# A change to a kernel

A Trainium2 kernel in raw Bass. Each change is traced through the code before it is run; then its result is given, and at the end why.

## The inputs

From the reference program:

~~~python
D_MODEL = 1024
BATCH = 1
SEQ = 256
DEPTH = 2
DEC_BATCH = 8
DEC_SEQ = 4
PAST_LEN = 2048
PAGE_SIZE = 128
MIX_WIDTH = D_MODEL
CONV_WIDTH = MIX_WIDTH // 2
CONV_K = 3
DN_HEADS = 4
DN_HEAD_DIM = (MIX_WIDTH - CONV_WIDTH) // DN_HEADS
DN_WIDTH = DN_HEADS * DN_HEAD_DIM
DN_CONV_K = 4
DN_CHUNK = 64
D_FF = 2816
N_EXPERTS = 8
TOP_K = 2
D_EXPERT = D_FF // 2
N_DENSE = (DEPTH + 1) // 2
N_MOE = DEPTH // 2
DEEPNORM_ALPHA = (2.0 * DEPTH) ** 0.25
DEEPNORM_BETA = (8.0 * DEPTH) ** -0.25
LN_EPS = 1e-5
RMS_EPS = 1e-6
OFF_CB = 0
OFF_CC = OFF_CB + CONV_WIDTH
OFF_CH = OFF_CC + CONV_WIDTH
OFF_QKV = OFF_CH + CONV_WIDTH
OFF_Z = OFF_QKV + 3 * DN_WIDTH
OFF_BETA = OFF_Z + DN_WIDTH
OFF_A = OFF_BETA + DN_HEADS
P_TOTAL = OFF_A + DN_HEADS
kernel_name = 'hymba_conv_gdn_deepnorm_adaln_step'
F32 = jnp.float32
_drawn_inputs = setup_inputs
def setup_inputs(seed: int = 0) -> dict:
    key = jax.random.key(seed)
    ks = jax.random.split(key, 32)
    nrm = jax.random.normal
    d = D_MODEL
    dt = jnp.exp(jax.random.uniform(ks[10], (DEPTH, DN_HEADS), F32, np.log(1e-3), np.log(1e-1)))
    return {
        'x_prompt': nrm(ks[0], (BATCH, SEQ, d), F32),
        'x_sample': nrm(ks[1], (DEC_BATCH, DEC_SEQ, d), F32),
        'state_conv': nrm(ks[2], (DEPTH, DEC_BATCH, CONV_K - 1, CONV_WIDTH), F32),
        'state_dn_conv': nrm(ks[3], (DEPTH, DEC_BATCH, DN_CONV_K - 1, 3 * DN_WIDTH), F32),
        'state_dn': 0.1 * nrm(ks[4], (DEPTH, DEC_BATCH, DN_HEADS, DN_HEAD_DIM, DN_HEAD_DIM), F32),
        'c_prompt': nrm(ks[5], (BATCH, d), F32),
        'c_sample': nrm(ks[6], (DEC_BATCH, d), F32),
        'w_in': nrm(ks[7], (DEPTH, d, P_TOTAL), F32) * d ** -0.5,
        'conv_w': nrm(ks[8], (DEPTH, CONV_K, CONV_WIDTH), F32) * CONV_K ** -0.5,
        'dn_conv_w': nrm(ks[9], (DEPTH, DN_CONV_K, 3 * DN_WIDTH), F32) * DN_CONV_K ** -0.5,
        'a_log': jnp.log(jax.random.uniform(ks[11], (DEPTH, DN_HEADS), F32, 1.0, 16.0)),
        'dt_bias': dt + jnp.log(-jnp.expm1(-dt)),
        'dn_norm_w': 1.0 + 0.02 * nrm(ks[12], (DEPTH, DN_HEAD_DIM), F32),
        'w_out': nrm(ks[13], (DEPTH, MIX_WIDTH, d), F32) * MIX_WIDTH ** -0.5 * DEEPNORM_BETA,
        'w_ada': nrm(ks[14], (DEPTH, d, 6 * d), F32) * d ** -0.5 * 0.2,
        'b_ada': 0.02 * nrm(ks[15], (DEPTH, 6 * d), F32),
        'ln_g': 1.0 + 0.02 * nrm(ks[16], (DEPTH, 2, d), F32),
        'ln_b': 0.02 * nrm(ks[17], (DEPTH, 2, d), F32),
        'w_ff_gate': nrm(ks[18], (N_DENSE, d, D_FF), F32) * d ** -0.5,
        'w_ff_up': nrm(ks[19], (N_DENSE, d, D_FF), F32) * d ** -0.5,
        'w_ff_down': nrm(ks[20], (N_DENSE, D_FF, d), F32) * D_FF ** -0.5 * DEEPNORM_BETA,
        'w_router': nrm(ks[21], (N_MOE, d, N_EXPERTS), F32) * d ** -0.5,
        'b_router': 0.01 * nrm(ks[22], (N_MOE, N_EXPERTS), F32),
        'w_exp_gate': nrm(ks[23], (N_MOE, N_EXPERTS, d, D_EXPERT), F32) * d ** -0.5,
        'w_exp_up': nrm(ks[24], (N_MOE, N_EXPERTS, d, D_EXPERT), F32) * d ** -0.5,
        'w_exp_down': nrm(ks[25], (N_MOE, N_EXPERTS, D_EXPERT, d), F32) * D_EXPERT ** -0.5 * DEEPNORM_BETA,
    }
def setup_inputs(seed=0):
    import zlib
    import numpy as np
    out = dict(_drawn_inputs(seed))
    spreads = {}
    factors = {'dn_norm_w': 7.359, 'b_router': 4.078}
    for name, (base, spread) in spreads.items():
        noise = np.random.default_rng([zlib.crc32(name.encode()), seed]).standard_normal(out[name].shape)
        drawn = base * np.exp(spread * noise) if base else spread * noise
        out[name] = jnp.asarray(drawn.astype(out[name].dtype))
    for name, factor in factors.items():
        out[name] = (out[name] * factor).astype(out[name].dtype)
    return out
~~~

## The kernel

This version passes the check below. Parts that the changes do not touch are left out, as marked.

~~~python
from contextlib import ExitStack
import concourse.bass as bass
from concourse import mybir
F32 = mybir.dt.float32
F32R = mybir.dt.float32r
ALU = mybir.AluOpType
ACT = mybir.ActivationFunctionType
AX_X = mybir.AxisListType.X
P = 128
D = 1024
KT = D // P
NP_ = 256
# ... lines 13 to 15 left out
N = NP_ + NS
# ... lines 17 to 29 left out
NE = 8
DX = FF // 2
XT = DX // P
# ... lines 33 to 48 left out
GRP = {'A': (2, 3, [0, 1, 2, 3]), 'B': (6, 7, [4, 5, 6, 7])}
XCB = -(-DX // 256)
XUP = 2 * XCB
XD_K = [6, XT - 6]
XDB = D // 256
XB = XUP + 2 * XDB
XRAW = 8
XSPLIT = 4
TT = 96
NTT = N // TT
DENSE = 2
CAPS = [min(N, 2 * N // (r + 1)) for r in range(NE)]
CAPS = [c + c % 2 for c in CAPS]
# ... lines 62 to 74 stand in the diff
        SPREAD.append(P // _rest)
    else:
        SLOTS.append((_r, SLOT_OFF[_r], CAPS[_r]))
# ... lines 78 to 90 stand in the diff
        if r < DENSE:
            for b in range(XB):
                if b < XUP:
# ... lines 94 to 99 stand in the diff
                    out.append((r, b, 4, CHUNK[b // 4] * P))
# ... lines 101 to 103 left out
def columns(i, w_):
    step = 512 // SPREAD[i]
    return [(a, min(a + step, w_)) for a in range(0, w_, step)]
def boxes(i, w_):
    cs = columns(i, w_)
    wide = cs[0][1] - cs[0][0]
    last = cs[-1][1] - cs[-1][0]
    n_ = SLOTS[i][2]
    if last == wide:
        return [(n_ * len(cs), 0, wide)]
    return [(n_ * len(cs), 0, last), (n_ * (len(cs) - 1), last, wide)]
# ... lines 115 to 117 left out
def halves_of(n_):
    return sum(len(TILES[DENSE + x // 2]) for x in range(n_))
# ... lines 120 to 126 stand in the diff
FIRST3 = (7, 0)
def paired(l, c):
# ... lines 129 to 134 left out
    last = []
    def more_ada(n=1):
        for _ in range(n):
# ... lines 138 to 301 left out
Y_BANKS = {(0, 0): 3, (1, 0): 7, (2, 0): 5, (0, 1): 2, (1, 1): 0, (2, 1): 1}
Y_AT = {8: (0, 0), 9: (1, 0), 11: (2, 0), 12: (0, 1), 15: (1, 1), 16: (2, 1)}
Y_ROWS = [min(P, N - c * P) for c in range(3)]
# ... lines 305 to 366 left out
        elif s[0] in ('pt', 'wo') and s[3] == 0:
# ... lines 368 to 371 left out
DOWN_BANKS = ((0, 1), (7, 2))
UP_CB = FF // 256
UP_ROUNDS = UP_CB // 3
DOWN_K = [8, 8, 6]
# ... lines 376 to 416 left out
HOMES = [home_of(*x) for x in THREE]
# ... lines 418 to 442 left out
def rep(ap, at, n):
    a = ap.unsqueeze(at)
    shape = list(a.shape)
    shape[at] = n
    return a.broadcast_to(shape)
def program(nc, ins, outs, steps=None):
    steps = STEPS if steps is None else steps
    with ExitStack() as ctx:
# ... lines 451 to 453 left out
        def S(name):
            if name not in sems:
                sems[name] = ctx.enter_context(nc.semaphore(name))
            return sems[name]
        bank = [ctx.enter_context(nc.psum_tensor(f"bank{i}", [P, 512], F32)) for i in range(8)]
# ... lines 459 to 475 left out
        ident = sb("ident", [P, P])
# ... lines 477 to 504 left out
        def at(name, off, shape, dt=F32):
# ... lines 506 to 572 left out
        X = nc.alloc_sbuf_tensor_at("X", [P, NU, P], F32, offset=hi_at)
# ... lines 574 to 593 left out
        WTM = at("WTM", TT_O + KT * N + 2 * N, [P, 2, NS])
# ... lines 595 to 603 left out
        def at_m(name, off, shape, dt=F32):
            n = 1
            for x in shape[1:]:
                n *= x
            assert mask_at + 4 * (off + n) <= limit, (name, mask_at + 4 * (off + n) - limit)
            return nc.alloc_sbuf_tensor_at(name, shape, dt, offset=mask_at + 4 * off)
# ... lines 610 to 623 left out
        YSH = at_m("YSH", 2048, [P, 2, D], F32R)
        YSL = at_m("YSL", 4096, [P, 2, D], F32R)
# ... lines 626 to 628 left out
        hi_x = list(hi)
        for i in (2, 3):
            hi_x.append(at_m(f"hi{i}", o, [P, BLK], F32R)); o += BLK
        ST = at_m("ST", o, [P, len(SLOTS), N], F32R); o += len(SLOTS) * N
        UG = at_m("UG", o, [P, KT, NSLOT])
        GLB = at_m("GLB", o, [P, 2, D])
        ZO = at_m("ZO", o + 2 * D, [P, 3, D]); o += KT * NSLOT
        OH = at_m("OH", o, [TT, NTT, NSLOT], F32R)
# ... lines 637 to 643 left out
        HRX = nc.alloc_sbuf_tensor_at("HRX", [P, XT, WMAX], F32, offset=uh_at)
# ... lines 645 to 647 left out
        IOTA = at_m("IOTA", o, [TT, WMAX]); o += WMAX
        IDX = at_m("IDX", o, [P, NE]); o += NE
        PR = at_m("PR", o, [TT, NTT, NE]); o += NTT * NE
        EQ = at_m("EQ", o, [TT, NTT, NE]); o += NTT * NE
        SELP = at_m("SELP", o, [TT, 2 * NTT + 1, NE]); o += (2 * NTT + 1) * NE
        SEL = SELP[:, NTT:2 * NTT, :]
# ... lines 654 to 669 stand in the diff
        def x_raw(g):
            return raw_x[g % XRAW][:, 0:XG[g][2] * XG[g][3]]
        def turned(r, ci):
# ... lines 673 to 675 left out
            for f in range(0, CHUNK[ci], 2):
                n_f = min(2, CHUNK[ci] - f)
                out.append((slice(4 * ci + f, 4 * ci + f + n_f), slice(0, w_),
# ... lines 679 to 684 stand in the diff
            dve.tensor_tensor(lo_x[g % XRAW][:, 0:XG[g][2] * XG[g][3]], x_raw(g),
                              hi_x[g % XSPLIT][:, 0:XG[g][2] * XG[g][3]].bitcast(F32),
                              ALU.subtract).then_inc(S("x_lo_made"), 1)
        def walk(fn):
            fills = [0] * 8
            for i, s in enumerate(steps):
# ... lines 691 to 700 left out
        def _(sp):
# ... lines 702 to 714 left out
            def step(s, i, base):
# ... lines 716 to 760 left out
                elif k == 'ffn':
# ... lines 762 to 779 left out
                    for r in range(0, 2):
                        for b in range(6):
# ... lines 782 to 784 left out
                            sp.wait_ge(S(name), r * 6 + (v - 6))
                            src = wd[k0 * P:(k0 + kk) * P, bass.ds((r * 2 + b // 3) * 256, 256)]
                            sp.dma_start(dst(n + b, kk), src.rearrange("(k p) n -> p k n", p=P)).then_inc(
                                S(f"raw_full{(n + b) % RAW}"), 16)
                    for b in range(12):
# ... lines 790 to 800 stand in the diff
                        elif g < XRAW:
                            sp.wait_ge(S("x_added"), 4)
                        else:
                            sp.wait_ge(S("x_mm"), g - XRAW + 1)
# ... lines 805 to 824 left out
            def then(ins_):
                count[0] += 1
                ins_.then_inc(S("pool_step"), 1)
                pool.wait_ge(S("pool_step"), count[0])
# ... lines 829 to 895 left out
        def _(pe):
# ... lines 897 to 903 left out
            def tiles(base, b, t, m, kt, xh, xl, start=True, stop=True, nth=1, last=True):
                s_ = half_of(m)
                wh = hi[s_][:, 0:kt * 256].rearrange("p (k n) -> p k n", k=kt)
# ... lines 907 to 909 left out
                             xh[:, k, :], xl[:, k, :], start and k == 0, stop and k == kt - 1)
                return mm
            def x_tiles(b, t, g, xh, xl, start=True, stop=True):
                _, _, kk, w_ = XG[g]
                wh = hi_x[g % XSPLIT][:, 0:kk * w_].rearrange("p (k n) -> p k n", k=kk)
                wl = lo_x[g % XRAW][:, 0:kk * w_].rearrange("p (k n) -> p k n", k=kk)
                for k in range(kk):
                    mm = mm3(bank[b][:, 0:N], wh[:, k, t * P:t * P + P], wl[:, k, t * P:t * P + P],
                             xh[:, k, :], xl[:, k, :], start and k == 0, stop and k == kk - 1)
                return mm
            def slot_tiles(out, g, xh, xl, start, stop):
                _, _, kk, w_ = XG[g]
                wh = hi_x[g % XSPLIT][:, 0:kk * w_].rearrange("p (k n) -> p k n", k=kk)
                wl = lo_x[g % XRAW][:, 0:kk * w_].rearrange("p (k n) -> p k n", k=kk)
                for k in range(kk):
                    pe.matmul(out, xh[:, k, :], wh[:, k, :], start=start and k == 0, stop=False)
                    pe.matmul(out, xh[:, k, :], wl[:, k, :], start=False, stop=False)
                    mm = pe.matmul(out, xl[:, k, :], wh[:, k, :], start=False, stop=stop and k == kk - 1)
                return mm
            def rest_block(g):
                r, b, kk, w_ = XG[g]
# ... lines 931 to 933 left out
                pe.wait_ge(S(f"x_full{g % XRAW}"), 16 * (g // XRAW + 1))
# ... lines 935 to 948 left out
                else:
# ... lines 950 to 953 left out
                    if first and h == 0:
                        pe.wait_ge(S("y_scaled"), DENSE * XDB)
# ... lines 956 to 959 left out
                for k in range(kk):
                    for q, (c0, c1) in enumerate(columns(i, w_)):
# ... lines 962 to 967 stand in the diff
            def sum_part(x, src, first=False, last=False):
# ... lines 969 to 1012 left out
            def step(s, i, base):
# ... lines 1014 to 1410 left out
                elif k == 'moe':
# ... lines 1412 to 1426 left out
                    for q in range(QTR):
# ... lines 1428 to 1431 left out
                        for d in (2 * q, 2 * q + 1):
# ... lines 1433 to 1439 stand in the diff
                            pe.wait_ge(read[7], base[7] + 1)
# ... lines 1441 to 1443 left out
                    pe.wait_ge(S("logits_copied"), 1)
# ... lines 1445 to 1460 stand in the diff
                    turn_u(3)
                    for v, u in enumerate(UG_ORDER):
                        d, c0, c1 = u // 2, UG_CUT[u % 2], UG_CUT[u % 2 + 1]
                        if v == 0:
# ... lines 1465 to 1467 left out
                            pe.wait_ge(S("uth_made"), 3)
# ... lines 1469 to 1475 stand in the diff
                        if v >= 6:
# ... lines 1477 to 1488 left out
                    def slot_masks(i):
# ... lines 1490 to 1504 left out
                        if i == len(SLOTS) - 1:
                            for c in range(NTT):
                                mm = pe.matmul(bank[6 + i % 2][0:1 + NSEQ, N + 8:N + 8 + w_], seqs[0:TT, c // 2, :],
                                               OH[:, c, off:off + w_].bitcast(F32), start=(c == 0), stop=(c == NTT - 1))
# ... lines 1509 to 1514 stand in the diff
                            pe.wait_ge(S("dg_made"), 1)
                            for c in range(NTT):
                                mm = pe.matmul(bank[1][:, c * TT:c * TT + TT], ones[0:TT, :],
                                               DG[:, r, c, :], start=True, stop=True)
                            mm.then_inc(S("gb_summed"), 1)
                        rest_due(g)
                        pe.wait_ge(S("x_lo_made"), g + 1)
                        if g == 1:
                            pe.wait_ge(S("ug_read_act"), KT)
                            pe.wait_ge(S("ug_read_dve"), KT)
                        if b < XUP:
# ... lines 1526 to 1529 left out
                        else:
                            cb = (b - XUP) // 2
                            k0 = XD_K[0] * (b % 2)
                            if b < XUP + 2:
# ... lines 1534 to 1539 stand in the diff
                                mm = x_tiles(4 + 2 * (cb % 2) + t, t, g, XHH[:, k0:k0 + kk, :], XHL[:, k0:k0 + kk, :],
                                             b % 2 == 0, b % 2 == 1)
                        mm.then_inc(S("x_mm"), 1)
# ... lines 1543 to 1562 left out
                    def turn_rest(r, ci):
# ... lines 1564 to 1573 left out
                        for j, fs in enumerate(rest_tiles(i, ci)):
                            w_ = SLOTS[i][2] * len(fs)
                            mm = pe.transpose(bank[(0 if ci == 2 else 4) + j][:, 2 * P:2 * P + w_],
# ... lines 1577 to 1597 stand in the diff
                        pe.wait_ge(read[3], base[3] + j)
# ... lines 1599 to 1620 left out
                    for g in range(XFIRST[DENSE], NX):
                        r, b, kk, w_ = XG[g]
                        rs = r - DENSE
                        rest_due(g)
                        pe.wait_ge(S("x_lo_made"), g + 1)
                        if b == 0:
                            pe.wait_ge(S("ugl_made"), rs + 1)
                        if g == XFIRST[DENSE]:
# ... lines 1629 to 1631 left out
                            pe.wait_ge(S("y_scaled"), DENSE * XDB)
# ... lines 1633 to 1678 left out
        def _(act):
# ... lines 1680 to 1685 left out
            def hi_part(m):
                n, cols = SPLITS[m]
# ... lines 1688 to 1693 stand in the diff
                    act.wait_ge(S("x_mm"), g - XSPLIT + 1)
                act.activation(hi_x[q][:, 0:XG[g][2] * XG[g][3]], x_raw(g), ACT.Copy).then_inc(S("x_hi_made"), 1)
            def past_in(l):
                act.dma_start(SIN[0:24, 0:QT * P], ins['state_dn_conv'][l].rearrange("s k c -> (s k) c")).then_inc(S("past_loaded"), 16)
                act.dma_start(SIN[0:16, QT * P:], ins['state_conv'][l].rearrange("s k c -> (s k) c")).then_inc(S("past_loaded"), 16)
            def scale_x(ab):
                for d in range(KT):
                    op = act.activation(xT[:, d, :], xT[:, d, :], ACT.Identity, bias=ab[:, 1, d:d + 1],
                                        scale=ab[:, 0, d:d + 1])
# ... lines 1703 to 1713 left out
            def step(s, i, base):
# ... lines 1715 to 1954 left out
                elif k == 'ffn':
# ... lines 1956 to 1977 left out
                    for b in range(2 * UP_CB, FFN_BLOCKS):
# ... lines 1979 to 1984 left out
                        if x in (3, 6, 9):
                            q = x // 3 - 1
# ... lines 1987 to 1993 stand in the diff
                        v = slice(x // NTT * 512, x // NTT * 512 + 512)
# ... lines 1995 to 2001 stand in the diff
# ... lines 2002 to 2005 left out
                    for u in range(0, 2 * KT, 2):
                        v = UG_ORDER.index(u)
                        act.wait_ge(S("ug_full"), v + 1)
# ... lines 2009 to 2017 stand in the diff
                            act.wait_ge(S("gb_summed"), r + 1)
                            act.copy(GB[:, :], bank[1][:, 0:N]).then_inc(S("gb_made"), 1)
                        if b < XUP and b % 2 == 0:
                            act.wait_ge(S("x_mm"), g + 1)
# ... lines 2022 to 2024 left out
                        elif b < XUP:
                            act.wait_ge(S("xhf_made"), r * XCB + (j + 1))
                            act.activation(XHH[:, 2 * j:2 * j + n_t, :], XHF[:, 0:n_t, :], ACT.Copy).then_inc(S("xhh_made"), 1)
# ... lines 2028 to 2118 left out
        def _(dve):
            count = [0]
            count_u = [0]
            def then(ins_):
                count[0] += 1
                ins_.then_inc(S("dve_step"), 1)
                dve.wait_ge(S("dve_step"), count[0])
# ... lines 2126 to 2181 left out
            def step(s, i, base):
# ... lines 2183 to 2600 left out
                elif k == 'ffn':
# ... lines 2602 to 2628 left out
                    for cb in range(4):
# ... lines 2630 to 2640 left out
                        for t in range(2):
# ... lines 2642 to 2644 left out
                            if (cb, t) == (3, 0):
                                last.then_inc(S("x_added"), 1)
                        last.then_inc(S(f"down_read{cb % 2}"), 1)
                    dve.wait_ge(S("down_read1"), 3)
                    dve.nop().then_inc(S("x_added"), 1)
                elif k == 'moe':
# ... lines 2651 to 2657 stand in the diff
                    def first_of(src, top, dst):
                        then(dve.tensor_tensor(EQ[:, :, :], src, rep(top, 2, NE), ALU.is_equal))
                        then(dve.tensor_tensor(EQ[:, :, :], EQ[:, :, :], rep(IDX[0:TT, :], 1, NTT), ALU.mult))
# ... lines 2661 to 2672 stand in the diff
                        dve.tensor_tensor(UTL[:, x % NTT, v], bank[x][0:TT, :], UTH[:, x % NTT, v].bitcast(F32),
# ... lines 2674 to 2680 stand in the diff
                    then(dve.tensor_reduce(NLE[:, :], RNX[:, :, :], AX_X, ALU.add))
# ... lines 2682 to 2687 left out
                    def onehot(r):
                        dve.tensor_tensor(OH[:, :, SLOT_OFF[r]:SLOT_OFF[r] + CAPS[r]], rep(IOTA[:, 0:CAPS[r]], 1, NTT),
                                          rep(POSR[:, :, r], 2, CAPS[r]), ALU.is_equal).then_inc(S("onehot_made"), 1)
# ... lines 2691 to 2693 left out
                    onehot(DENSE + 1)
# ... lines 2695 to 2707 stand in the diff
                        then(dve.tensor_reduce(top, PR[:, :, :], AX_X, ALU.add))
# ... lines 2709 to 2715 stand in the diff
                        op.then_inc(S("dg_made"), 1)
                    dve.wait_ge(S("x_scaled"), 2 * l + 2)
                    dve.wait_ge(S("u_split"), QTR * (l + 1))
                    for u in range(1, 2 * KT, 2):
                        v = UG_ORDER.index(u)
                        dve.wait_ge(S("ug_full"), v + 1)
# ... lines 2722 to 2736 stand in the diff
                            dve.wait_ge(S("x_mm"), g + 1)
# ... lines 2738 to 2744 left out
                            dve.nop().then_inc(S("xhf_made"), 1)
                            dve.wait_ge(S("xhh_made"), r * XCB + (j + 1))
                            dve.tensor_tensor(XHL[:, 2 * j:2 * j + n_t, :], XHF[:, 0:n_t, :],
                                              XHH[:, 2 * j:2 * j + n_t, :].bitcast(F32), ALU.subtract).then_inc(S("xh_split"), 1)
# ... lines 2749 to 2872 left out
~~~

## The check

Each version is built for the chip and then run in the instruction-level simulator with its race detector on. The run must end, and the outputs must be finite and agree with the reference within bounds. A version can fail by a data race, a semaphore race, a deadlock, NaN or inf, wrong values, a read of memory that it has not written, or a refusal by the build. The simulator fills memory that was never written with NaN and refuses most reads of bytes that still belong to an earlier tile.

## Change 1, to the kernel above

~~~diff
--- before.py
+++ after.py
@@ -62,13 +62,24 @@
 SLOTS = []
 SLOT_OFF = {}
 SPREAD = []
+WMAX = max(CAPS[DENSE:])
+SHARED = NE
+TAIL = P // 4
+SHARED_FROM = {DENSE: P + TAIL, DENSE + 1: P}
+assert 2 * N - 3 * (SHARED_FROM[DENSE] + 1) <= SHARED_FROM[DENSE + 1]
+for _r in SHARED_FROM:
+    assert CAPS[_r] - SHARED_FROM[_r] <= TAIL
+    CAPS[_r] = SHARED_FROM[_r]
 for _r in range(DENSE, NE):
+    if _r == NE - 1:
+        SLOT_OFF[SHARED] = sum(w_ for _, _, w_ in SLOTS)
+        SHARED_SLOT = len(SLOTS)
+        SLOTS.append((SHARED, SLOT_OFF[SHARED], TAIL))
+        SPREAD.append(P // TAIL)
     SLOT_OFF[_r] = sum(w_ for _, _, w_ in SLOTS)
     _rest = CAPS[_r] - P
-    assert _rest <= P // 2
+    assert _rest <= TAIL
     if _rest > 0:
-        _rest = P // 4 if _rest <= P // 4 else P // 2
-        CAPS[_r] = P + _rest
         SLOTS.append((_r, SLOT_OFF[_r] + _rest, P))
         SPREAD.append(1)
         SLOTS.append((_r, SLOT_OFF[_r], _rest))
@@ -78,13 +89,20 @@
         SPREAD.append(1)
 NSLOT = sum(w_ for _, _, w_ in SLOTS)
 TILES = {r: [i for i, t in enumerate(SLOTS) if t[0] == r] for r in range(DENSE, NE)}
-WMAX = max(CAPS[DENSE:])
-UG_CUT = (0, 336, NSLOT)
+UG_CUT = (0, SLOT_OFF[DENSE + 2], NSLOT)
 UG_ORDER = [0, 2, 4, 1, 3, 5, *range(6, 2 * (D // 128))]
 CHUNK = [4, 4, 3]
 DOWN = [(0, 0), (0, 1), (1, 0), (1, 1), (0, 2), (1, 2)]
 SUP = 4 * len(CHUNK)
 SB = SUP + len(DOWN)
+SHARED_AT = {(0, b): (x,) for x, b in enumerate((1, 3, 5, 7, 8, 10))}
+SHARED_AT.update({(1, b): (6 + b,) for b in range(12)})
+ROUTER_PE = ("logits_made", "logits_turned", "placed")
+ROUTER_DVE = ("logits_shifted", "sel_made", "experts_ranked")
+SHARED_ACT = ("gate0", "gate1", "turned0", "gate2", "turned1", "turned2", "high0", "high1")
+SHARED_DVE = ("ranked", "hidden0", "hidden1", "hidden2", "low0", "low1")
+SHARED_TURN = {5: 0, 9: 1, 13: 2}
+SHARED_TURN_BANK = (6, 6, 4)
 def x_blocks():
     out = []
     for r in range(NE):
@@ -94,6 +112,11 @@
                     out.append((r, b, KT, min(256, DX - b // 2 * 256)))
                 else:
                     out.append((r, b, XD_K[b % 2], 256))
+                for x in SHARED_AT.get((r, b), ()):
+                    if x < SUP:
+                        out.append((SHARED, x, 4, CHUNK[x // 4] * P))
+                    else:
+                        out.append((SHARED, x, CHUNK[DOWN[x - SUP][1]], 512))
         else:
             for b in range(SB):
                 if b < SUP:
@@ -120,7 +143,7 @@
 XG = x_blocks()
 NX = len(XG)
 XFIRST = [next(g for g, t in enumerate(XG) if t[0] == r) for r in range(NE)]
-REST = [g for g, t in enumerate(XG) if t[0] >= DENSE and len(TILES[t[0]]) > 1]
+REST = [g for g, t in enumerate(XG) if DENSE <= t[0] < NE and len(TILES[t[0]]) > 1]
 REST_AHEAD = 2
 def lows_due(g):
     return [x for x in (g + 2, g + 3) if x < NX and x - g == (2 if x in REST else 3)]
@@ -654,16 +677,21 @@
         SE2 = at_m("SE2", o, [TT, NTT, NE]); o += NTT * NE
         POSM = at_m("POSM", o, [TT, NTT, NE]); o += NTT * NE
         POSR = at_m("POSR", o, [TT, NTT, NE]); o += NTT * NE
-        GATR = at_m("GATR", o, [TT, NTT, NE]); o += NTT * NE
+        GATR = at_m("GATR", o, [TT, NTT, NE + 1]); o += (NTT + 1) * NE
         PP = at_m("PP", o, [TT, NTT, NE, NE]); o += NTT * NE * NE
         RNK = at_m("RNK", o, [TT, NE, NE]); o += NE * NE
         RNX = at_m("RNX", o, [TT, NE, NE]); o += NE * NE
         KEY = at_m("KEY", o, [TT, NE]); o += NE
         NLE = at_m("NLE", o, [TT, NE]); o += NE
         RED = at_m("RED", o, [TT, 8]); o += 8
-        EID = at_m("EID", o, [TT, NE], mybir.dt.int32); o += NE
+        EID = at_m("EID", o, [TT, NE + 1], mybir.dt.int32); o += 2 * NE
+        OVER = at_m("OVER", o, [TT, NE + 1]); o += 2 * NE
         GSL = at_m("GSL", o, [P, len(SLOTS)]); o += len(SLOTS)
         SO = at_m("SO", o, [1 + NSEQ, CAPS[NE - 1]]); o += CAPS[NE - 1]
+        SHX = at_m("SHX", o, [P, 2, P])
+        YHX = at_m("YHX", o, [P, 2 * P], F32R); o += 2 * P
+        YLX = at_m("YLX", o, [P, 2 * P], F32R); o += 2 * P
+        HRS = at_m("HRS", o, [P, XT, TAIL]); o += XT * TAIL
         MT9 = at_m("MT9", 2048 + D, [1 + NSEQ, D])
         G7 = at_m("G7", 4096 + D, [P, D])
         block = ctx.enter_context(nc.Block())
@@ -679,6 +707,9 @@
                             bank[b0 + f // 2][:, 0:n_f * w_].rearrange("p (f w) -> p f w", f=n_f)))
             return out
         def x_lo(dve, g):
+            if XG[g][0] == SHARED:
+                dve.nop().then_inc(S("x_lo_made"), 1)
+                return
             dve.wait_ge(S("x_hi_made"), g + 1)
             if g in REST:
                 dve.wait_ge(S("rest_mm"), REST.index(g) + 1)
@@ -790,11 +821,15 @@
                         owner.append(('lo', m + b))
                 elif k == 'moe':
                     wg, wu, wd = ins['w_exp_gate'], ins['w_exp_up'], ins['w_exp_down']
+                    eids = {}
                     for g, (r, b, kk, w_) in enumerate(XG):
                         if g == 0:
-                            sp.wait_ge(S("experts_ranked"), 1)
+                            sp.wait_ge(S("router_dve"), ROUTER_DVE.index("experts_ranked") + 1)
                         if b == 0:
-                            eid = sp.value_load(EID[0:1, r:r + 1], min_val=0, max_val=NE - 1)
+                            if r == SHARED:
+                                sp.wait_ge(S("shared_dve"), 1)
+                            eids[r] = sp.value_load(EID[0:1, r:r + 1], min_val=0, max_val=NE - 1)
+                        eid = eids[r]
                         if g < RAW:
                             name, v = slot_freed(g)
                             sp.wait_ge(S(name), v)
@@ -962,6 +997,41 @@
                         mm = pe.matmul(bank[to][n_ * q:n_ * q + n_, 0:c1 - c0], x_[:, k, :], w[:, k, c0:c1],
                                        start=first and k == 0, stop=last and k == kk - 1)
                 mm.then_inc(S("rest_mm"), 1)
+            def shared_block(g):
+                r, b, kk, w_ = XG[g]
+                i, off = SHARED_SLOT, SLOT_OFF[SHARED]
+                pe.wait_ge(S(f"x_full{g % XRAW}"), 16 * (g // XRAW + 1))
+                if b == 6:
+                    pe.wait_ge(S("y_scaled"), XDB)
+                if b < SUP:
+                    ci, up, half = b // 4, b // 2 % 2, b % 2
+                    x_, to = UG[:, 4 * half:4 * half + 4, off:off + TAIL], 4 + up
+                    first, last = half == 0, half == 1
+                    if first and ci > 0 and up:
+                        pe.wait_ge(S("shared_dve"), SHARED_DVE.index(f"hidden{ci - 1}") + 1)
+                    elif first and ci > 0:
+                        pe.wait_ge(S("shared_act"), SHARED_ACT.index(f"gate{ci - 1}") + 1)
+                else:
+                    h, q = DOWN[b - SUP]
+                    x_, to = HRS[:, 4 * q:4 * q + kk, :], 6 + h
+                    first, last = q == 0, q == 2
+                    pe.wait_ge(S("shared_act"), SHARED_ACT.index("turned2" if q == 2 else "turned1") + 1)
+                w = x_raw(g).rearrange("p (k n) -> p k n", k=kk)
+                for k in range(kk):
+                    for q, (c0, c1) in enumerate(columns(i, w_)):
+                        mm = pe.matmul(bank[to][TAIL * q:TAIL * q + TAIL, 0:c1 - c0], x_[:, k, :], w[:, k, c0:c1],
+                                       start=first and k == 0, stop=last and k == kk - 1)
+                mm.then_inc(S("x_mm"), 1)
+                if b in SHARED_TURN:
+                    ci = SHARED_TURN[b]
+                    to = SHARED_TURN_BANK[ci]
+                    pe.wait_ge(S("shared_dve"), SHARED_DVE.index(f"hidden{ci}") + 1)
+                    if ci == 0:
+                        pe.wait_ge(S("st_read"), len(SLOTS))
+                    if ci == 2:
+                        pe.wait_ge(S("shared_act"), SHARED_ACT.index("gate2") + 1)
+                    n_ = TAIL * CHUNK[ci]
+                    pe.transpose(bank[to][:, 2 * P:2 * P + n_], SHX[0:n_, 1, :], ident[0:n_, 0:n_]).then_inc(S("shared_turned"), 1)
             def rest_due(g):
                 if g + REST_AHEAD in REST:
                     rest_block(g + REST_AHEAD)
@@ -1433,7 +1503,7 @@
                             mm = pe.matmul(bank[6][32 * (d % 4):32 * (d % 4) + 32, 0:N], WR[:, d, :], U32[:, d, :],
                                            start=(d < 4), stop=(d >= 4))
                         if q == QTR - 1:
-                            mm.then_inc(S("logits_made"), 1)
+                            mm.then_inc(S("router_pe"), 1)
                         if q == 0:
                             turn_u(0)
                         if q == 1:
@@ -1445,16 +1515,16 @@
                     for c in range(NTT):
                         mm = pe.matmul(bank[7][0:TT, NE * c:NE * c + NE], pb[:, c * TT:c * TT + TT], sel[:, 0:NE],
                                        start=False, stop=(c == NTT - 1))
-                    mm.then_inc(S("logits_turned"), 1)
+                    mm.then_inc(S("router_pe"), 1)
                     turn_u(1, (1, 2))
                     spin(5, 0, 10)
-                    pe.wait_ge(S("sel_made"), 1)
+                    pe.wait_ge(S("router_dve"), ROUTER_DVE.index("sel_made") + 1)
                     v = bank[6][0:TT, 4 * NE:8 * NE]
                     pe.matmul(v, tri[0:TT, 0:TT], SELP[:, NTT:2 * NTT + 1, :].rearrange("p c j -> p (c j)"), start=True, stop=False)
                     for x in (2, 1, 0):
                         mm = pe.matmul(v, ones[0:TT, 0:TT], SELP[:, x:x + NTT + 1, :].rearrange("p c j -> p (c j)"),
                                        start=False, stop=(x == 0))
-                    mm.then_inc(S("placed"), 1)
+                    mm.then_inc(S("router_pe"), 1)
                     for b in (3, 4, 5):
                         fill(base, b)
                     turn_u(2)
@@ -1469,7 +1539,7 @@
                             pe.wait_ge(S("utl_made"), 1)
                             pe.wait_ge(S("onehot_made"), 2)
                         if v == 3:
-                            pe.wait_ge(S("onehot_made"), NE - DENSE)
+                            pe.wait_ge(S("onehot_made"), NE - DENSE + 1)
                         if 3 <= v < 6:
                             pe.wait_ge(S("uth_made"), v + 1)
                             pe.wait_ge(S("utl_made"), v + 1)
@@ -1509,6 +1579,10 @@
                         mm.then_inc(S("st_full"), 1)
                     for g in range(XFIRST[DENSE]):
                         r, b, kk, w_ = XG[g]
+                        if r == SHARED:
+                            rest_due(g)
+                            shared_block(g)
+                            continue
                         j = b // 2
                         if b == XUP - 2:
                             pe.wait_ge(S("x_gate_read"), r * XCB + j)
@@ -1534,6 +1608,13 @@
                                 pe.wait_ge(S("xh_split"), r * XCB + (XD_K[0] // 2 if b == XUP else XCB))
                             if r == 0 and b == XUP:
                                 pe.wait_ge(S("st_read"), len(SLOTS))
+                            if b == XUP:
+                                pe.wait_ge(S("shared_act"), SHARED_ACT.index("gate1" if r == 0 else "turned2") + 1)
+                                pe.wait_ge(S("shared_dve"), SHARED_DVE.index("hidden0" if r == 0 else "hidden2") + 1)
+                            if b == XUP + 2 and r == 0:
+                                pe.wait_ge(S("shared_act"), SHARED_ACT.index("turned0") + 1)
+                            elif b == XUP + 2:
+                                pe.wait_ge(S("shared_dve"), SHARED_DVE.index("low1") + 1)
                             if b % 2 == 0 and (cb > 1 or r > 0):
                                 pe.wait_ge(S("y_scaled"), r * XDB + (cb - 1))
                             for t in range(2):
@@ -1577,21 +1658,23 @@
                                               HFX[0:w_, 1, j * P:j * P + P], ident[0:w_, 0:w_])
                         mm.then_inc(S("rest_turned"), 1)
                     def scatter(r, pair, banks):
+                        extra = TILES[r][1:] + ([SHARED_SLOT] if r == DENSE + 1 else [])
                         for x, b in enumerate(banks):
                             d = 2 * pair + x
                             i = TILES[r][0]
                             w_ = SLOTS[i][2]
                             pe.matmul(bank[b][:, 0:N], YSH[0:w_, 0, d * P:d * P + P], ST[0:w_, i, :], start=True, stop=False)
                             mm = pe.matmul(bank[b][:, 0:N], YSL[0:w_, 0, d * P:d * P + P], ST[0:w_, i, :],
-                                           start=False, stop=(len(TILES[r]) == 1))
-                        for i in TILES[r][1:]:
+                                           start=False, stop=(not extra))
+                        for i in extra:
                             w_ = SLOTS[i][2]
+                            yh, yl = (YHX[:, :], YLX[:, :]) if i == SHARED_SLOT else (YSH[:, 1, :], YSL[:, 1, :])
                             for x, b in enumerate(banks):
                                 d = 2 * pair + x
                                 step = 512 // SPREAD[i]
                                 q, c = d % 4 * P // step * w_, d // 4 * step + d * P % step
-                                pe.matmul(bank[b][:, 0:N], YSH[q:q + w_, 1, c:c + P], ST[q:q + w_, i, :], start=False, stop=False)
-                                mm = pe.matmul(bank[b][:, 0:N], YSL[q:q + w_, 1, c:c + P], ST[q:q + w_, i, :],
+                                pe.matmul(bank[b][:, 0:N], yh[q:q + w_, c:c + P], ST[q:q + w_, i, :], start=False, stop=False)
+                                mm = pe.matmul(bank[b][:, 0:N], yl[q:q + w_, c:c + P], ST[q:q + w_, i, :],
                                                start=False, stop=True)
                         mm.then_inc(S("sc_full"), 1)
                     def gate_rows(j):
@@ -1688,6 +1771,9 @@
                 act.wait_ge(S(f"raw_full{n % RAW}"), 16 * (n // RAW + 1))
                 act.activation(hi[half_of(m)][:, 0:cols], raw[:, n % RAW, 0:cols], ACT.Copy).then_inc(S("hi_made"), 1)
             def x_hi(g):
+                if XG[g][0] == SHARED:
+                    act.nop().then_inc(S("x_hi_made"), 1)
+                    return
                 q = g % XSPLIT
                 act.wait_ge(S(f"x_full{g % XRAW}"), 16 * (g // XRAW + 1))
                 if g >= XSPLIT:
@@ -1987,7 +2073,7 @@
                             act.wait_ge(S(f"down_read{q % 2}"), q // 2 + 2)
                             squares(2 * q, 2)
                 elif k == 'moe':
-                    act.wait_ge(S("logits_made"), 1)
+                    act.wait_ge(S("router_pe"), ROUTER_PE.index("logits_made") + 1)
                     act.copy(pb[:, 0:N], bank[6][:, 0:N]).then_inc(S("logits_copied"), 1)
                     def ut_hi(x):
                         act.wait_ge(S("ut_full"), x + 1)
@@ -1995,7 +2081,7 @@
                         act.copy(UTH[:, x % NTT, v], bank[x][0:TT, :]).then_inc(S("uth_made"), 1)
                     for x in range(3):
                         ut_hi(x)
-                    act.wait_ge(S("logits_shifted"), 1)
+                    act.wait_ge(S("router_dve"), ROUTER_DVE.index("logits_shifted") + 1)
                     act.activation(PR[:, :, :], PR[:, :, :], ACT.Exp).then_inc(S("router_exp"), 1)
                     for x in range(3, 6):
                         ut_hi(x)
@@ -2009,9 +2095,33 @@
                         act.copy(UG[:, u // 2, 0:UG_CUT[1]], bank[v % 6][:, 0:UG_CUT[1]]).then_inc(S("ug_read_act"), 1)
                         if u in (6, 10, 14):
                             x_hi((u - 6) // 4)
+                    def shared_act(g):
+                        b, w_ = XG[g][1], XG[g][3]
+                        if b in (1, 5, 9):
+                            act.wait_ge(S("x_mm"), g + 1)
+                            if b > 1:
+                                act.wait_ge(S("shared_dve"), SHARED_DVE.index(f"hidden{b // 4 - 1}") + 1)
+                            for n_, c0, c1 in boxes(SHARED_SLOT, w_):
+                                op = act.activation(SHX[0:n_, 0, c0:c1], bank[4][0:n_, c0:c1], ACT.Silu)
+                            op.then_inc(S("shared_act"), 1)
+                        if b in SHARED_TURN:
+                            ci = SHARED_TURN[b]
+                            n_ = CHUNK[ci]
+                            act.wait_ge(S("shared_turned"), ci + 1)
+                            act.activation(HRS[:, 4 * ci:4 * ci + n_, :],
+                                           bank[SHARED_TURN_BANK[ci]][:, 2 * P:2 * P + TAIL * n_].rearrange(
+                                               "p (f w) -> p f w", f=n_), ACT.Copy).then_inc(S("shared_act"), 1)
+                        if b in (16, 17):
+                            h = b - 16
+                            act.wait_ge(S("x_mm"), g + 1)
+                            act.activation(YHX[:, P * h:P * h + P], bank[6 + h][:, 0:P], ACT.Copy,
+                                           scale=GSL[:, SHARED_SLOT:SHARED_SLOT + 1]).then_inc(S("shared_act"), 1)
                     for g in range(XFIRST[DENSE]):
                         r, b, kk, w_ = XG[g]
                         x_hi(g + 3)
+                        if r == SHARED:
+                            shared_act(g)
+                            continue
                         j = b // 2
                         n_t = w_ // P
                         if b == XUP - 2:
@@ -2651,7 +2761,7 @@
                     for j in range(NE):
                         dve.memset(IDX[:, j:j + 1], float(NE - j))
                     dve.memset(SELP[:, :, :], 0.0)
-                    dve.wait_ge(S("logits_turned"), 1)
+                    dve.wait_ge(S("router_pe"), ROUTER_PE.index("logits_turned") + 1)
                     lg = bank[7][0:TT, 0:NTT * NE].rearrange("p (c j) -> p c j", c=NTT)
                     top, red = RED[:, 0:NTT], RED[:, NTT:2 * NTT]
                     then(dve.tensor_reduce(top, lg, AX_X, ALU.max))
@@ -2661,12 +2771,12 @@
                         then(dve.tensor_reduce(red, EQ[:, :, :], AX_X, ALU.max))
                         then(dve.tensor_tensor(dst[:, :, :], EQ[:, :, :], rep(red, 2, NE), ALU.is_equal))
                     first_of(lg, top, SEL)
-                    dve.tensor_tensor(PR[:, :, :], lg, rep(top, 2, NE), ALU.subtract).then_inc(S("logits_shifted"), 1)
+                    dve.tensor_tensor(PR[:, :, :], lg, rep(top, 2, NE), ALU.subtract).then_inc(S("router_dve"), 1)
                     then(dve.scalar_tensor_tensor(SE2[:, :, :], SEL[:, :, :], -3.0e38, lg, ALU.mult, ALU.add))
                     then(dve.tensor_reduce(top, SE2[:, :, :], AX_X, ALU.max))
                     first_of(SE2[:, :, :], top, SE2)
                     then(dve.tensor_tensor(SEL[:, :, :], SEL[:, :, :], SE2[:, :, :], ALU.add))
-                    dve.nop().then_inc(S("sel_made"), 1)
+                    dve.nop().then_inc(S("router_dve"), 1)
                     def ut_lo(x):
                         dve.wait_ge(S("uth_made"), x + 1)
                         v = slice(x // NTT * 512, x // NTT * 512 + 512)
@@ -2674,7 +2784,7 @@
                                           ALU.subtract).then_inc(S("utl_made"), 1)
                     ut_lo(0)
                     ut_lo(1)
-                    dve.wait_ge(S("placed"), 1)
+                    dve.wait_ge(S("router_pe"), ROUTER_PE.index("placed") + 1)
                     idx = IDX[0:TT, :]
                     then(dve.scalar_tensor_tensor(KEY[:, :], bank[6][0:TT, 7 * NE:8 * NE], float(NE), idx, ALU.mult, ALU.add))
                     then(dve.tensor_tensor(RNX[:, :, :], rep(KEY[:, :], 1, NE), rep(KEY[:, :], 2, NE), ALU.is_le))
@@ -2695,13 +2805,28 @@
                     ut_lo(2)
                     for r in range(DENSE + 2, NE):
                         onehot(r)
+                    tail = OH[:, :, SLOT_OFF[SHARED]:SLOT_OFF[SHARED] + TAIL]
+                    other = PP[:, :, 0:TAIL // NE, :].rearrange("p c a b -> p c (a b)")
+                    for r, to in ((DENSE, tail), (DENSE + 1, other)):
+                        op = dve.tensor_tensor(to, rep(IOTA[:, SHARED_FROM[r]:SHARED_FROM[r] + TAIL], 1, NTT),
+                                               rep(POSR[:, :, r], 2, TAIL), ALU.is_equal)
+                    then(op)
+                    dve.tensor_tensor(tail, tail.bitcast(F32), other, ALU.add).then_inc(S("onehot_made"), 1)
                     then(dve.tensor_tensor(RNX[:, :, :], RNK[:, :, :], rep(idx, 1, NE), ALU.mult))
                     then(dve.tensor_reduce(RED[:, :], RNX[:, :, :], AX_X, ALU.add))
-                    dve.tensor_scalar(EID[:, :], RED[:, :], -1.0, float(NE), ALU.mult, ALU.add).then_inc(S("experts_ranked"), 1)
+                    dve.tensor_scalar(EID[:, 0:NE], RED[:, :], -1.0, float(NE), ALU.mult, ALU.add).then_inc(S("router_dve"), 1)
                     for x in range(3, 6):
                         ut_lo(x)
                     for q in range(QTR):
                         u_low(l, q)
+                    big = OVER[:, NE:NE + 1]
+                    pick = RED[:, DENSE + 1:DENSE + 2]
+                    then(dve.tensor_tensor(OVER[:, 0:NE], RNK[:, DENSE, :], KEY[:, :], ALU.mult))
+                    then(dve.tensor_reduce(big, OVER[:, 0:NE], AX_X, ALU.add))
+                    then(dve.tensor_scalar(big, big, NE * SHARED_FROM[DENSE] + NE + 0.5, None, ALU.is_gt))
+                    then(dve.tensor_tensor(OVER[:, 0:1], RED[:, DENSE:DENSE + 1], pick, ALU.subtract))
+                    then(dve.scalar_tensor_tensor(OVER[:, 0:1], OVER[:, 0:1], big, pick, ALU.mult, ALU.add))
+                    dve.tensor_scalar(EID[:, NE:NE + 1], OVER[:, 0:1], -1.0, float(NE), ALU.mult, ALU.add).then_inc(S("shared_dve"), 1)
                     def gates():
                         dve.wait_ge(S("router_exp"), 1)
                         then(dve.tensor_tensor(PR[:, :, :], PR[:, :, :], SEL[:, :, :], ALU.mult))
@@ -2709,7 +2834,9 @@
                         then(dve.reciprocal(top, top))
                         then(dve.tensor_tensor(PR[:, :, :], PR[:, :, :], rep(top, 2, NE), ALU.mult))
                         then(dve.tensor_tensor(PP[:, :, :, :], rank_of, rep(PR[:, :, :], 2, NE), ALU.mult))
-                        then(dve.tensor_reduce(GATR[:, :, :], PP[:, :, :, :], AX_X, ALU.add))
+                        then(dve.tensor_reduce(GATR[:, :, 0:NE], PP[:, :, :, :], AX_X, ALU.add))
+                        then(dve.tensor_tensor(GATR[:, :, NE], GATR[:, :, DENSE], GATR[:, :, DENSE + 1], ALU.subtract))
+                        then(dve.scalar_tensor_tensor(GATR[:, :, NE], GATR[:, :, NE], big, GATR[:, :, DENSE + 1], ALU.mult, ALU.add))
                         for c in range(NTT):
                             op = dve.tensor_tensor(DG[:, :, c, :], rep(ident[0:TT, 0:TT], 1, DENSE),
                                                    rep(GATR[:, c, 0:DENSE], 2, TT), ALU.mult)
@@ -2722,15 +2849,35 @@
                         dve.tensor_copy(UG[:, u // 2, UG_CUT[1]:UG_CUT[2]],
                                         bank[v % 6][:, 0:UG_CUT[2] - UG_CUT[1]]).then_inc(S("ug_read_dve"), 1)
                         if u == 3:
-                            dve.wait_ge(S("experts_ranked"), 1)
+                            dve.wait_ge(S("router_dve"), ROUTER_DVE.index("experts_ranked") + 1)
                             gates()
                         if u in (9, 13):
                             x_lo(dve, (u - 9) // 4)
                     x_lo(dve, 2)
+                    def shared_dve(g):
+                        b, w_ = XG[g][1], XG[g][3]
+                        if b in (3, 7, 11):
+                            ci = b // 4
+                            dve.wait_ge(S("x_mm"), g + 1)
+                            dve.wait_ge(S("shared_act"), SHARED_ACT.index(f"gate{ci}") + 1)
+                            if ci > 0:
+                                dve.wait_ge(S("shared_turned"), ci)
+                            for n_, c0, c1 in boxes(SHARED_SLOT, w_):
+                                op = dve.tensor_tensor(SHX[0:n_, 1, c0:c1], SHX[0:n_, 0, c0:c1], bank[5][0:n_, c0:c1], ALU.mult)
+                            op.then_inc(S("shared_dve"), 1)
+                        if b in (16, 17):
+                            h = b - 16
+                            v = slice(P * h, P * h + P)
+                            dve.wait_ge(S("shared_act"), SHARED_ACT.index(f"high{h}") + 1)
+                            dve.scalar_tensor_tensor(YLX[:, v], bank[6 + h][:, 0:P], GSL[:, SHARED_SLOT:SHARED_SLOT + 1],
+                                                     YHX[:, v].bitcast(F32), ALU.mult, ALU.subtract).then_inc(S("shared_dve"), 1)
                     for g in range(XFIRST[DENSE]):
                         r, b, kk, w_ = XG[g]
                         for x in lows_due(g):
                             x_lo(dve, x)
+                        if r == SHARED:
+                            shared_dve(g)
+                            continue
                         j = b // 2
                         n_t = w_ // P
                         if b < XUP and b % 2 == 1:
~~~

### Trace

**Step 1, inventory, hunk by hunk.**
- Slot table: `CAPS` cut for ranks 2 and 3, new slot `SHARED` = 8 of width `TAIL` = 32; `SPREAD`, `NSLOT`, `UG_CUT`.
- `SHARED_AT`, four name tuples, `x_blocks`: shared blocks go into the streams of ranks 0 and 1.
- `REST` drops rank 8.
- Memory: `GATR`, `EID`, `OVER`, `SHX`, `YHX`, `YLX`, `HRS`.
- `x_lo`, `x_hi`: a nop for shared blocks, on `x_lo_made`, `x_hi_made`.
- SP: `eids`, waits on `router_dve`, `shared_dve`.
- PE: `shared_block` in banks 4 to 7, `router_pe`, `onehot_made` 7, guards at `XUP`, `scatter` with an extra slot.
- ACT: `shared_act`, router waits.
- DVE: router renames, `tail`, `OVER`, `EID[:, 8]`, `GATR[:, :, 8]`, `shared_dve`.

**Step 2, slot numbers.** N = 288 and NTT = 3. CAPS start as 288, 288, 192, 144, 116, 96, 82, 72. `WMAX` = 192 is taken before the cut; then rank 2 becomes 160 and rank 3 becomes 128. The asserts give 576 - 483 = 93 <= 128, 32 <= 32 and 16 <= 32. Slots are (2,32,128), (2,0,32), (3,160,128), (4,288,116), (5,404,96), (6,500,82), (8,582,32), (7,614,72). There are eight, as before, and `SHARED_SLOT` = 6. NSLOT = 686 and `UG_CUT` = (0, 288, 686), whose second piece is 398 columns, inside one bank. Can both ranks overflow? Rank 2 at 161 forces rank 3 to at most 93, so no.

**Step 3, choice of expert.** `KEY` = 8·count + idx, with idx 1 to 8. Count 160 gives at most 1288 and count 161 at least 1289; the threshold is 1280 + 8.5 = 1288.5, which separates them. The product with `rep(idx, 1, NE)` shows that `RNK` is [rank, expert], so `RNK[:, DENSE, :]` picks rank 2's key. The blend gives RED[2] when big is 1 and RED[3] otherwise; `GATR[:, :, NE]` is blended the same way. Each dependent DVE step is inside `then`.

**Step 4, tail one-hot.** IOTA slices are 160:192 and 128:160, within 192. `other` is 4 × 8 = 32 columns of `PP`. `then(op)` waits for the second compare before the add; the compares complete in DVE order. `PP` is rewritten only later, in `gates`. `onehot_made` reaches 6 + 1 = 7, provided the omitted line makes rank 2's, and PE's wait is 7. Columns 0:288 need only ranks 2 and 3.

**Step 5, merged router counters.** PE raises `router_pe` for logits, turned, placed in that order; DVE raises `router_dve` for shifted, sel, ranked. Each counter has one producer, and the `sel_made` nop follows a `then` that waits on a later DVE operation. The indices match the waits.

**Step 6, stream order.** g0, g1 = (0,0), (0,1); g2 = (8,0); g5 = (8,1); g8, g11, g13, g16 are shared 2 to 5; g18 to g25 are rank 0's down blocks. g26 = (1,0), g27 = (8,6), up to g49 = (8,17); g50 to g57 are rank 1's down blocks; rank 2 starts at 58. `x_mm` rises once per g, shared ones included, so SP's `g - XRAW + 1` holds. At g2 SP waits `shared_dve` 1, which DVE raises before the UG copies. `eids[r]` keeps rank 0's value across the shared load.

**Step 7, phase counters.** ACT, in block order: b1 gate0; b5 gate1, turned0; b9 gate2, turned1; b13 turned2; b16 high0; b17 high1. This is `SHARED_ACT`. DVE: ranked, b3, b7, b11, b16, b17. This is `SHARED_DVE`. The turns at b5, b9 and b13 need hidden0 to hidden2, made from b3, b7 and b11. hidden1 needs turn 1 of b5, and hidden2 needs two turns, the second at b9. No cycle appears.

**Step 8, banks.** Shared gate and up sums use banks 4 and 5, first at g2, after g1's two `ug_read` waits. Rank 0's down at g18 waits gate1 (count 2) and hidden0 (count 2). Its banks 6 and 7 wait turned0. b6 waits `y_scaled` 4, which frees all four banks. b12 writes bank 6 after turned1. The turn at b13 writes bank 4 after gate2 and hidden2. g50 waits turned2 and hidden2; g52 waits low1. Each reuse has a closing wait.

**Step 9, shapes.** Width 512 gives four 128-column pieces at partitions 0, 32, 64, 96; width 384 gives three, hence `SHX[0:96, 1, :]`. The transpose lands 96 columns, viewed as 3 × 32 in `HRS[:, 8:11, :]`. In `scatter`, d = 5 gives q = 32, c = 128, matching `YHX`'s half 1. Bank 6's mask reads precede the first turn by `pe.wait_ge(S("st_read"), len(SLOTS))`.

**Step 10, does `shared_block` b5 deadlock on `st_read`?** It runs after (0,10), before (0,11). The lines that call `slot_masks` are left out. If the last mask came at b = 11, or were keyed to a shared g, PE would stop. The printed lines do not decide it.

**Step 11, memory.** `SHX` and `YHX` share an offset. `YHX` is first written at b16, after `x_mm` of b16, which follows turned2; every reader of `SHX` is done by then. Growth is -256 - 96 + 8 + 8 + 16 + 512 + 352 = 544 words. The limit is not shown.

**Step 12, the new nops.** `act.nop().then_inc(S("x_hi_made"), 1)` has no wait in front. The PSUM page warns that a nop's increment can fire while an earlier engine instruction is in flight. x_hi(4) is an activation and x_hi(5) a nop; between them stands `XHH`'s activation, not waited on. On silicon the nop might supply count 5, which DVE's x_lo(4) takes as the activation's. The same holds between x_lo(1) and x_lo(2), though the u = 15 copy, with its own wait, stands between. Intervening cross-engine waits make the early increment remote in time, but no line orders it. Whether the race check models a nop as retiring out of order with its own engine is not settled by the code.

**Step 13, operands.** Raw blocks stay fp32 because `x_lo` skips them, and `UG` and `HRS` are fp32; `YHX`, `YLX` and `ST` are F32R. `UG` at column 582 is written by DVE's half, closed at g1. `scatter` of rank 3 follows the low1 wait of g52.

**Step 14, weighing.** Capacity, selection, counters, banks and aliasing all close. The riskiest new access is `YHX` over `SHX`, closed by `act.wait_ge(S("x_mm"), g + 1)` at b16. What remains is the unguarded nop increments, a possible semaphore race, then the unseen mask schedule, a possible deadlock. Neither is certain from the printed lines, so the forecast leans to a pass with real doubt.

Verdict before the run: it passes the check (chance of passing: 63 in 100).

### Result

The version failed with a semaphore race.

~~~text
SemaphoreRace: Activation (I-11892) increments semaphore 242:x_hi_made from 2 to 3 and is not ordered after DVE (I-14484)'s wait for it >= 2, which can be met by Activation (I-11887) (incremented it to 2) and also by this update: on hardware the wait may pass after either.
~~~

## Trying a fix

Step 12 found it. I-11887 is `x_hi(1)`, I-11892 shared `x_hi(2)`'s nop, raising `x_hi_made` from 2 to 3; DVE I-14484 is `x_lo(1)`'s wait for 2. Each nop must wait for earlier counts; `x_lo`'s nop has the same slip.

~~~diff
--- before.py
+++ after.py
@@ -709,4 +709,5 @@
         def x_lo(dve, g):
             if XG[g][0] == SHARED:
+                dve.wait_ge(S("x_lo_made"), g)
                 dve.nop().then_inc(S("x_lo_made"), 1)
                 return
@@ -1773,4 +1774,5 @@
             def x_hi(g):
                 if XG[g][0] == SHARED:
+                    act.wait_ge(S("x_hi_made"), g)
                     act.nop().then_inc(S("x_hi_made"), 1)
                     return
~~~

Blocks reach `x_hi` and `x_lo` in rising g, so exactly g increments come first. Waiting for g puts each nop's increment after all that an earlier wait counted. Both waits depend only on work their own engine has already issued, so they add no cycle, and no memory is added. The left-out mask schedule behind `st_read` and another counter or data race hidden by this early message remain the risk; a pass is more likely. Chance of passing: 76 in 100.

The patched version passed the check.

The run confirms that the two waits close the reported race and that no deadlock or second fault follows; the patched version was not run on a chip. No run tested the `x_lo` hunk alone. It is a cure: shared blocks keep their count, and ACT and DVE give up only issuing past the nop while the preceding counted operation is in flight. Rising g throughout rests partly on left-out lines. The sentence that each nop must wait for earlier counts is stricter than the rule: an increment is also safe when it is ordered after the wait that it could meet, and the nop of `x_hi(5)` already was.

## Why change 1 failed

The rule comes from the PSUM page: a nop is a sequencer instruction, and its increment can fire while the engine instruction before it is still in flight. Before the change each `x_hi` was an activation on a strict FIFO engine, so its increment came after the earlier one. A chip could be harmed: DVE could subtract a `hi_x` half not yet written from the raw block. How often was not measured.

The trace in hindsight. Step 12 found the mechanism and then argued it away: "Intervening cross-engine waits make the early increment remote in time, but no line orders it." Remoteness in time is no ordering, and the PSUM page it cited already says that such an increment is not a completion signal.

It also picked `x_hi(4)` and `x_hi(5)`, where its claim is false. At g = 1 DVE passes `x_lo(4)`'s wait for `x_hi_made` 5 before its nop raises `xhf_made`, and ACT waits for that `xhf_made` before `XHH`'s activation, which stands in front of the nop `x_hi(5)`. That nop therefore comes after the wait and cannot supply count 5. For the pair of blocks 1 and 2, where the race lies, the step wrote only of `x_lo`. The line `x_hi((u - 6) // 4)` puts `x_hi(1)` at u = 10 and the nop `x_hi(2)` at u = 14. The UG copies between them wait on `ug_full`, and no printed wait there names `x_hi_made`.

Step 14 then called the finding possible and forecast a pass. Step 5 had asked the right question of the `sel_made` nop: the `then` calls in front of it wait for DVE operations later than the subtract that raises `logits_shifted`, so that nop cannot stand in for it. The nop of `x_hi(2)` had no such wait. The second suspicion, the mask schedule of step 10, remains in the patched version with those lines unchanged, and no deadlock came of it.

To carry over. When a change replaces some counted engine instructions by nops that raise the same semaphore, check whether a nop's increment can stand in for the preceding instruction's; intervening work alone does not order them. What does is an explicit drain or a wait in front of the nop, the wait either for the completion of that instruction or of a later engine instruction of the same engine, or for something that another engine raises only after its own wait for that count.
